# A change to a kernel

A Trainium2 kernel in raw Bass. Each change is traced through the code before it is run; then its result is given, and at the end why.

## The inputs

From the reference program:

~~~python
D_MODEL = 1024
BATCH = 1
SEQ = 1024
DEPTH = 1
DEC_BATCH = 1
DEC_SEQ = 512
PAST_LEN = 128
HEAD_DIM = 64
DIFF_HEADS = 4
DIFF_QK_DIM = HEAD_DIM
DIFF_V_DIM = 2 * HEAD_DIM
GQA_HEADS = 8
GQA_KV_HEADS = 2
GQA_GROUP = GQA_HEADS // GQA_KV_HEADS
DIFF_WIDTH = DIFF_HEADS * DIFF_V_DIM
GQA_WIDTH = GQA_HEADS * HEAD_DIM
MIX_WIDTH = DIFF_WIDTH + GQA_WIDTH
COL_SIZES = (DIFF_HEADS * 2 * DIFF_QK_DIM,
             DIFF_HEADS * 2 * DIFF_QK_DIM,
             DIFF_HEADS * DIFF_V_DIM,
             GQA_HEADS * HEAD_DIM,
             GQA_KV_HEADS * HEAD_DIM,
             GQA_KV_HEADS * HEAD_DIM)
IN_COLS = sum(COL_SIZES)
SPLITS = [int(v) for v in np.cumsum(COL_SIZES)[:-1]]
ROPE_THETA = 500000.0
PARTIAL_ROPE_DIM = HEAD_DIM // 4
AXIAL_THETA = 10000.0
GRID_W = 64
Q_BLOCK = 128
N_MEM = 256
XATTN_HEADS = 4
XATTN_HEAD_DIM = D_MODEL // XATTN_HEADS
D_FF = 2816
CONV_WIDTH = 3
EPS = 1e-6
kernel_name = "hybrid_diff_gqa2d_memxattn_convffn_encoder"
def setup_inputs(seed: int = 0) -> dict:
    key = jax.random.key(seed)
    ks = jax.random.split(key, 26)
    f32 = jnp.float32
    def nrm(k, shape, scale):
        return jax.random.normal(k, shape, f32) * scale
    def gain(k, shape):
        return 1.0 + 0.02 * jax.random.normal(k, shape, f32)
    L = DEPTH
    return {
        "x_prompt": nrm(ks[0], (BATCH, SEQ, D_MODEL), 1.0),
        "x_sample": nrm(ks[1], (DEC_BATCH, DEC_SEQ, D_MODEL), 1.0),
        "mem_prompt": nrm(ks[2], (BATCH, N_MEM, D_MODEL), 1.0),
        "mem_sample": nrm(ks[3], (DEC_BATCH, N_MEM, D_MODEL), 1.0),
        "norm_mix_g": gain(ks[4], (L, D_MODEL)),
        "w_in": nrm(ks[5], (L, D_MODEL, IN_COLS), D_MODEL ** -0.5),
        "lambda_q1": nrm(ks[6], (L, DIFF_QK_DIM), 0.1),
        "lambda_k1": nrm(ks[7], (L, DIFF_QK_DIM), 0.1),
        "lambda_q2": nrm(ks[8], (L, DIFF_QK_DIM), 0.1),
        "lambda_k2": nrm(ks[9], (L, DIFF_QK_DIM), 0.1),
        "diff_subln_g": gain(ks[10], (L, DIFF_V_DIM)),
        "gqa_q_norm_g": gain(ks[11], (L, HEAD_DIM)),
        "gqa_k_norm_g": gain(ks[12], (L, HEAD_DIM)),
        "w_out": nrm(ks[13], (L, MIX_WIDTH, D_MODEL), MIX_WIDTH ** -0.5),
        "norm_xattn_g": gain(ks[14], (L, D_MODEL)),
        "norm_mem_g": gain(ks[15], (L, D_MODEL)),
        "w_xq": nrm(ks[16], (L, D_MODEL, D_MODEL), D_MODEL ** -0.5),
        "w_xkv": nrm(ks[17], (L, D_MODEL, 2 * D_MODEL), D_MODEL ** -0.5),
        "w_xo": nrm(ks[18], (L, D_MODEL, D_MODEL), D_MODEL ** -0.5),
        "norm_ffn_g": gain(ks[19], (L, D_MODEL)),
        "w_up": nrm(ks[20], (L, D_MODEL, 2 * D_FF), D_MODEL ** -0.5),
        "conv_w": nrm(ks[21], (L, CONV_WIDTH, 2 * D_FF), 0.5),
        "conv_b": nrm(ks[22], (L, 2 * D_FF), 0.02),
        "w_down": nrm(ks[23], (L, D_FF, D_MODEL), D_FF ** -0.5),
        "final_norm_g": gain(ks[24], (D_MODEL,)),
    }
def setup_inputs(seed=0):
    import zlib
    import numpy as np
    out = dict(_drawn_inputs(seed))
    spreads = {}
    factors = {'norm_mix_g': 2.926,
     'lambda_q1': 3.896,
     'lambda_k2': 8.0,
     'diff_subln_g': 4.718,
     'gqa_q_norm_g': 8.0,
     'gqa_k_norm_g': 8.0,
     'norm_xattn_g': 8.0,
     'norm_mem_g': 8.0,
     'norm_ffn_g': 5.308,
     'conv_b': 4.883,
     'final_norm_g': 2.858}
    for name, (base, spread) in spreads.items():
        noise = np.random.default_rng([zlib.crc32(name.encode()), seed]).standard_normal(out[name].shape)
        drawn = base * np.exp(spread * noise) if base else spread * noise
        out[name] = __import__('jax').numpy.asarray(drawn.astype(out[name].dtype))
    for name, factor in factors.items():
        out[name] = (out[name] * factor).astype(out[name].dtype)
    return out
~~~

## The kernel

This version passes the check below. Parts that the changes do not touch are left out, as marked.

~~~python
from contextlib import ExitStack
import numpy as np
import concourse.bass as bass
from concourse import mybir
F32 = mybir.dt.float32
F32R = mybir.dt.float32r
ALU = mybir.AluOpType
ACT = mybir.ActivationFunctionType
AX = mybir.AxisListType
P = 128
D = 1024
KT = D // P
SEQS = (1024, 512)
TOK = sum(SEQS)
NT = TOK // P
SEGS = [(0, 1024), (1024, 512)]
# ... lines 17 to 19 left out
HD = 64
# ... lines 21 to 36 left out
assert LAMBDA_INIT > 0.19 and NT == 12
# ... lines 38 to 54 left out
class RowNorm:
# ... lines 56 to 90 left out
    def pe_turn(self, pe, t):
# ... lines 92 to 94 left out
        for k in range(KT):
# ... lines 96 to 98 left out
    def act_hi(self, act, t):
        act.wait_ge(self.turned, t + 1)
        self.nc.scalar.copy(self.h_hi[:, :, t * P:(t + 1) * P],
                            self.psum[:, t % 2, :].rearrange("p (k c) -> p k c", k=KT)).then_inc(self.hi_done, 1)
    def dve_lo(self, dve, t):
        dve.wait_ge(self.hi_done, t + 1)
        self.nc.vector.tensor_tensor(self.h_lo[:, :, t * P:(t + 1) * P],
                                     self.psum[:, t % 2, :].rearrange("p (k c) -> p k c", k=KT),
# ... lines 107 to 150 left out
def memory_phase(nc, w_xkv, key_scratch, value_scratch, passed, h_hi, h_lo):
    with ExitStack() as ctx:
        sb = lambda n, s, d=F32: ctx.enter_context(nc.sbuf_tensor(f"mem_{n}", s, d))
        signals = []
        def sem(n):
            signals.append(ctx.enter_context(nc.semaphore(f"mem_{n}")))
            return signals[-1]
        SL = 2
        stage = sb("stage", [P, SL, KT, X_HD])
        w_hi, w_lo = sb("w_hi", [P, SL, KT, X_HD], F32R), sb("w_lo", [P, SL, KT, X_HD], F32R)
        res = sb("res", [P, 2, BANK])
        acc = ctx.enter_context(nc.psum_tensor("mem_acc", [P, 2, BANK], F32))
        stage_loaded = [sem(f"stage_loaded{s}") for s in range(SL)]
        hi_split, w_split = sem("hi_split"), sem("w_split")
        acc_done, res_done = sem("acc_done"), sem("res_done")
        stored = [sem(f"stored{s}") for s in range(2)]
        w_view = w_xkv.rearrange("(k p) n -> p k n", p=P)
        OUTS = 2 + MT
        block = ctx.enter_context(nc.Block())
        @block.sync
        def _(sp):
            for s in signals:
                sp.sem_inc(s, 1)
            with nc.sync.Fori(0, X_HEADS) as h:
                for s in range(SL):
                    sp.wait_ge(w_split, 1 + h * SL)
                    sp.dma_start(stage[:, s, :, :], w_view[:, :, bass.ds(h * X_HD + s * D, X_HD)]).then_inc(stage_loaded[s], 16)
        @block.gpsimd
        def _(pool):
            with nc.gpsimd.Fori(0, X_HEADS) as h:
                for s in range(SL):
                    pool.wait_ge(stage_loaded[s], 1 + h * 16 + 16)
                    pool.wait_ge(acc_done, 1 + h * OUTS)
                    pool.sem_inc(passed, 1)
                    nc.gpsimd.tensor_scalar(w_hi[:, s, :, :], stage[:, s, :, :], 1.0, 1.0, ALU.mult, ALU.mult).then_inc(hi_split, 1)
                    pool.wait_ge(hi_split, 1 + h * SL + s + 1)
                    nc.gpsimd.tensor_tensor(w_lo[:, s, :, :], stage[:, s, :, :], f32(w_hi[:, s, :, :]),
                                            ALU.subtract).then_inc(w_split, 1)
        @block.tensor
        def _(pe):
            with nc.tensor.Fori(0, X_HEADS) as h:
                for o in range(OUTS):
                    s = 0 if o < 2 else 1
                    pe.wait_ge(w_split, 1 + h * SL + s + 1)
                    pe.wait_ge(res_done, 1 + h * OUTS + max(o - 1, 0))
                    for k in range(KT):
                        if o < 2:
                            wh, wl = (w[:, 0, k, o * P:(o + 1) * P] for w in (w_hi, w_lo))
                            mh, ml = (m[:, k, 0:MEM_TOK] for m in (h_hi, h_lo))
                            trio = [(wh, mh), (wh, ml), (wl, mh)]
                            out = acc[:, o % 2, :]
                        else:
                            mh, ml = (m[:, k, (o - 2) * P:(o - 1) * P] for m in (h_hi, h_lo))
                            wh, wl = (w[:, 1, k, :] for w in (w_hi, w_lo))
                            trio = [(mh, wh), (mh, wl), (ml, wh)]
                            out = acc[:, o % 2, 0:X_HD]
                        for j, (a, b) in enumerate(trio):
                            ins = nc.tensor.matmul(out, a, b, start=(k == 0 and j == 0), stop=(k == KT - 1 and j == 2))
                    ins.then_inc(acc_done, 1)
        @block.scalar
        def _(act):
            with nc.scalar.Fori(0, X_HEADS) as h:
                for o in range(OUTS):
                    w = MEM_TOK if o < 2 else X_HD
                    act.wait_ge(acc_done, 1 + h * OUTS + o + 1)
                    act.wait_ge(stored[o % 2], 1 + h * 16 * (OUTS // 2) + 16 * (o // 2))
                    nc.scalar.copy(res[:, o % 2, 0:w], acc[:, o % 2, 0:w]).then_inc(res_done, 1)
                    act.wait_ge(res_done, 1 + h * OUTS + o + 1)
                    if o < 2:
                        act.dma_start(key_scratch[bass.ds(h * X_HD + o * P, P), :], res[:, o % 2, :]).then_inc(stored[o % 2], 16)
                    else:
                        act.dma_start(value_scratch[(o - 2) * P:(o - 1) * P, bass.ds(h * X_HD, X_HD)],
                                      res[:, o % 2, 0:X_HD]).then_inc(stored[o % 2], 16)
            for s in range(2):
                act.wait_ge(stored[s], 1 + 16 * X_HEADS * OUTS // 2)
def projection_steps(tiles):
    step = lambda kind, i: dict(kind=kind, tile=tiles[i])
    out = []
    for i in range(len(tiles) + 2):
        for sub in range(4):
            group = [dict(kind="proj", tile=tiles[i], sub=sub)] if i < len(tiles) else []
            if sub == 3 and i < len(tiles):
                group += [step("nat", i)]
            if 1 <= i <= len(tiles):
                group += [step(k, i - 1) for k in (("vmean",), (), ("vnorm",), ())[sub]]
            out.append(group)
# ... lines 237 to 326 stand in the diff
    UNITS = DIFF_HEADS if diff else GQA_GROUPS
    QV = 2 if diff else 4
    KV = 2 if diff else 1
    VEC = QV + KV
    VW = P if diff else HD
    V0 = VEC * HD
    SPT = 2 if diff else 1
    HEADS = 1 if diff else 4
    RING_KINDS = ("turn", "qkturn", "sumsq", "spread") if diff else ("turn", "qkturn")
    prologue = flat(projection_steps(range(SEQS[0] // P)))
    RING0 = count_ring(prologue, RING_KINDS)
    pairs, body_steps = unit_steps(HEADS, SPT, True)
    RING = count_ring(body_steps, RING_KINDS)
    _, last_steps = unit_steps(HEADS, SPT, False)
    count_ring(last_steps, RING_KINDS)
    assert RING0 % 2 == 0 and RING % 2 == 0
    count = lambda k: sum(s["kind"] == k for s in body_steps)
    NSC, NTURN, NPAIR = count("score"), count("turn"), len(pairs)
    LOADS = 3
    with ExitStack() as ctx:
        sb = lambda n, s, d=F32: ctx.enter_context(nc.sbuf_tensor(f"{kind}_{n}", s, d))
        signals = []
        def sem(n):
            signals.append(nc.alloc_semaphore(f"{kind}_{n}"))
            sems.append(signals[-1])
            return signals[-1]
        ps = lambda n, s: ctx.enter_context(nc.psum_tensor(f"{kind}_{n}", s, F32))
        stage = sb("stage", [P, 2, UNIT])
        w_hi, w_lo = sb("w_hi", [P, KT, UNIT], F32R), sb("w_lo", [P, KT, UNIT], F32R)
        nat = sb("nat", [P, 3, UNIT])
        stack = sb("stack", [P, VEC, TOK], F32R)
        k_lo = sb("k_lo", [P, KV, TOK], F32R)
        v_hi = sb("v_hi", [P, NT, P], F32R)
        v_lo = sb("v_lo", [P, NT, P], F32R) if diff else None
        prob = sb("prob", [P, 4, 1024])
        pt_hi, pt_lo = sb("pt_hi", [P, 2, BANK], F32R), sb("pt_lo", [P, 2, BANK], F32R)
        mixed = sb("mixed", [P, 2, 2 * P])
        max_neg, row_sum, inv = sb("max_neg", [P, 4]), sb("row_sum", [P, 4]), sb("inv", [P, 4])
        RW = 16 if diff else HD
        cos_t, sin_t = sb("cos", [P, NT, RW]), sb("sin", [P, NT, RW])
        rot_a, rot_b = sb("rot_a", [P, VEC, RW]), sb("rot_b", [P, VEC, RW])
        if diff:
            ones = sb("ones", [P, P])
            sq, ms = sb("sq", [P, 2 * P]), sb("ms", [P, 4])
            lam_in, lam, sub_gain = sb("lam_in", [P, 4, HD]), sb("lam", [P, 4]), sb("sub_gain", [P, 2])
        else:
            low_half = sb("low_half", [HD, 2 * P])
            gains = sb("gains", [P, VEC, HD])
            vstat, vrstd = sb("vstat", [P, 2, 8]), sb("vrstd", [P, 2, 8])
        ps_s = ps("scores", [P, 2, 1024])
        ps_t = ps("turn", [P, 2, BANK])
        ps_p = ps("proj", [P, BANK])
        ps_o = ps("acc", [P, BANK])
        stage_loaded = [sem(f"stage_loaded{s}") for s in range(2)]
        whi_done, w_split = sem("whi_done"), sem("w_split")
        ones_made, const_loaded = sem("ones_made"), sem("const_loaded")
        lam_sums, lam_exps = sem("lam_sums"), sem("lam_exps")
        proj_done, nat_filled, mean_done, vrstd_done = sem("proj_done"), sem("nat_filled"), sem("mean_done"), sem("vrstd_done")
        dve_chain, nat_ready, vhi_done, v_done = sem("dve_chain"), sem("nat_ready"), sem("vhi_done"), sem("v_done")
        qk_turned, stack_done = sem("qk_turned"), sem("stack_done")
        score_done, max_done, exp_done = sem("score_done"), sem("max_done"), sem("exp_done")
        inv_done, scaled, prob_done = sem("inv_done"), sem("scaled"), sem("prob_done")
        turned, pthi_done, mix_done = sem("turned"), sem("pthi_done"), sem("mix_done")
        ring_done = sem("ring_done")
        copied, sq_done, sumsq_done, rstd_done = sem("copied"), sem("sq_done"), sem("sumsq_done"), sem("rstd_done")
        diag_done, spread_done, out_done = sem("diag_done"), sem("spread_done"), sem("out_done")
        stored = [sem(f"stored{s}") for s in range(2)]
        w_view = w_in.rearrange("(k p) n -> p k n", p=P)
        N_CONST = 2 + (5 if diff else VEC)
        def q_blocks(slot):
            q = ps_t[:, slot, 0:QV * HD].rearrange("p (v c) -> p v c", c=P)
            return [q[h * HD:(h + 1) * HD, :, :] for h in range(2)]
        def k_block(slot, v):
            return ps_t[v * HD:(v + 1) * HD, slot, QV * HD:QV * HD + P]
        def ring_of(steps, kind_, pair):
            return next(s["ring"] for s in steps if s["kind"] == kind_ and s["pair"] == pair)
        def ring_of_turn(steps, n):
            return next(s["ring"] for s in steps if s["kind"] == "turn" and s["n"] == n)
        def units(eng, run):
            run(0, 0, prologue)
# ... lines 407 to 415 left out
        def _(sp):
            for s in signals:
                sp.sem_inc(s, 1)
            def load(u, k, first):
                if not (first and k < 2):
                    sp.wait_ge(w_split, 1 + u * KT + k - 1)
                for c0, width, at in ((DQ0, P, 0), (DK0, P, P), (DV0, P, 2 * P)) if diff else \
                        ((GQ0, 4 * HD, 0), (GK0, HD, 4 * HD), (GV0, HD, 5 * HD)):
                    sp.dma_start(stage[:, k % 2, at:at + width],
                                 w_view[:, k, bass.ds(u * width + c0, width)]).then_inc(stage_loaded[k % 2], 16)
            def finished(u, ring, steps, j):
                return (ring_done, 1 + ring + ring_of(steps, "spread", j) + 1) if diff else (out_done, 1 + u * NPAIR + j + 1)
            def run(u, ring, steps):
                for s in steps:
                    if s["kind"] == "wsplit":
                        load(u + 1, s["k"], False)
                    elif s["kind"] == "finish":
                        j = s["pair"]
                        seg, head, q = pairs[j]
                        t0 = SEGS[seg][0] + q * P
                        sp.wait_ge(*finished(u, ring, steps, j))
# ... lines 437 to 443 left out
            for k in range(KT):
# ... lines 445 to 449 left out
        def _(pool):
            def split(u, k):
                pool.wait_ge(stage_loaded[k % 2], 1 + u * (16 * LOADS * KT // 2) + 16 * LOADS * (k // 2 + 1))
                pool.wait_ge(proj_done, 1 + u * NT)
                pool.sem_inc(passed, 1)
                nc.gpsimd.tensor_scalar(w_hi[:, k, :], stage[:, k % 2, :], 1.0, 1.0, ALU.mult, ALU.mult).then_inc(whi_done, 1)
                pool.wait_ge(whi_done, 1 + u * KT + k + 1)
                nc.gpsimd.tensor_tensor(w_lo[:, k, :], stage[:, k % 2, :], f32(w_hi[:, k, :]),
                                        ALU.subtract).then_inc(w_split, 1)
            def run(u, ring, steps):
                for s in steps:
# ... lines 461 to 467 left out
                    elif s["kind"] == "vnorm":
# ... lines 469 to 474 left out
                        lo = v_lo[:, t % NT, :] if diff else v_hi[:, t % NT, HD:P]
                        nc.gpsimd.tensor_tensor(lo, v, f32(v_hi[:, t % NT, 0:VW]), ALU.subtract).then_inc(v_done, 1)
                    elif s["kind"] == "after" and s["m"] == 0:
                        n, S = s["n"], SEGS[pairs[s["pair"]][0]][1]
# ... lines 479 to 483 left out
                    elif s["kind"] == "wsplit":
                        split(u + 1, s["k"])
                    elif s["kind"] == "mean" and diff:
                        pool.wait_ge(ring_done, 1 + ring + ring_of(steps, "sumsq", s["pair"]) + 1)
# ... lines 488 to 490 left out
            for k in range(KT):
                split(0, k)
            units(nc.gpsimd, run)
        @block.tensor
        def _(pe):
            def run(u, ring, steps):
                def ring_slot(s):
                    if s["ring"] >= 2 or steps is not prologue:
                        pe.wait_ge(ring_done, 1 + ring + s["ring"] - 1)
                    return s["ring"] % 2
                for s in steps:
                    if s["kind"] == "proj":
                        t, sub = s["tile"], s["sub"]
                        if sub == 0:
                            pe.wait_ge(nat_filled, 1 + u * NT + t)
                        for k in (2 * sub, 2 * sub + 1):
                            if t % NT == 0:
                                pe.wait_ge(w_split, 1 + (u + t // NT) * KT + k + 1)
                            hh, hl = (h[:, k, (t % NT) * P:(t % NT + 1) * P] for h in (h_hi, h_lo))
                            for j, (a, b) in enumerate(((hh, w_hi), (hh, w_lo), (hl, w_hi))):
                                ins = nc.tensor.matmul(ps_p[:, 0:UNIT], a, b[:, k, :],
                                                       start=(k == 0 and j == 0), stop=(k == KT - 1 and j == 2))
                        if sub == 3:
                            ins.then_inc(proj_done, 1)
                        continue
                    if s["kind"] == "qkturn":
# ... lines 517 to 523 left out
                        continue
                    if s["kind"] not in ("score", "turn", "mix", "sumsq", "spread"):
                        continue
                    j = s["pair"]
                    seg, head, q = pairs[j]
                    t0, S = SEGS[seg]
                    if s["kind"] == "score":
# ... lines 531 to 534 left out
                        if n == 0:
                            pe.wait_ge(ring_done, 1 + ring)
                        elif seg == 1 and pairs[j - 1][0] == 0 and s["qt"] == 0 and s["m"] == 0:
                            done = max(x["ring"] for x in steps if x["kind"] == "qkturn" and x["tile"] < NT) + 1
                            pe.wait_ge(ring_done, 1 + ring + done)
# ... lines 540 to 543 left out
                        qcols = stack[:, qv, t0 + (q + s["qt"]) * P:t0 + (q + s["qt"] + 1) * P]
# ... lines 545 to 550 left out
                    elif s["kind"] == "turn":
# ... lines 552 to 557 left out
                        for kk in range(2):
                            for qt in range(2):
                                keys = slice((2 * c + kk) * P, (2 * c + kk + 1) * P)
                                ins = nc.tensor.transpose(ps_t[:, slot, kk * 2 * P + qt * P:kk * 2 * P + (qt + 1) * P],
                                                          prob[:, (2 * j + qt) % 4, keys], ident[:, :])
                        ins.then_inc(turned, 1)
                    elif s["kind"] == "mix":
                        n, c = s["n"], s["c"]
                        pe.wait_ge(ring_done, 1 + ring + ring_of_turn(steps, n) + 1)
                        if c == 0:
                            pe.wait_ge(copied if diff else out_done, 1 + u * NPAIR + j)
                            pe.wait_ge(v_done, 1 + u * NT + (SEQS[0] // P if seg == 0 else NT))
                        out = ps_o[:, 0:2 * P]
                        for kk in range(2):
# ... lines 572 to 574 left out
                            for i, (v, p) in enumerate(trio):
                                ins = nc.tensor.matmul(out, v[:, vt, :], p, start=(c == 0 and kk == 0 and i == 0),
                                                       stop=(s["last"] and kk == 1 and i == len(trio) - 1))
                        ins.then_inc(mix_done, 1)
                    elif s["kind"] == "sumsq" and diff:
# ... lines 580 to 583 left out
                        for qt in range(2):
                            ins = nc.tensor.matmul(ps_t[:, slot, qt:qt + 1], sq[:, qt * P:(qt + 1) * P],
                                                   ones[:, 0:1], start=True, stop=True)
                        ins.then_inc(sumsq_done, 1)
                    elif s["kind"] == "spread" and diff:
# ... lines 589 to 594 left out
        def _(act):
            def run(u, ring, steps):
                for s in steps:
# ... lines 598 to 608 left out
                    elif s["kind"] == "qkhi":
                        t, slot = s["tile"], s["ring"] % 2
                        act.wait_ge(qk_turned, 1 + u * NT + t + 1)
                        tile = slice(t % NT * P, (t % NT + 1) * P)
                        for side, src in enumerate(q_blocks(slot)):
# ... lines 614 to 618 left out
                    elif s["kind"] == "exp":
                        n, j = s["n"], s["pair"]
                        S = SEGS[pairs[j][0]][1]
# ... lines 622 to 624 left out
                        if s["m"] == 0 and g % 2 == 0 and g >= 4:
                            done = max(x["n"] for x in steps if x["kind"] == "turn" and x["pair"] == j - 2) + 1
# ... lines 627 to 630 left out
                    elif s["kind"] == "hi":
                        n, slot = s["n"], s["ring"] % 2
# ... lines 633 to 635 left out
                    elif s["kind"] == "out":
                        j = s["pair"]
# ... lines 638 to 647 left out
            if diff:
                loads = [(lam_in[:, n, :], v.partition_broadcast(P)) for n, v in enumerate(extra[:4])]
                loads += [(sub_gain[:, 0:1], extra[4].rearrange("(p a) -> p a", a=1))]
            else:
                loads = [(gains[:, v, :], extra[v // QV].partition_broadcast(P)) for v in range(VEC)]
# ... lines 653 to 659 left out
        def _(dve):
# ... lines 661 to 675 left out
            def split_qk(u, s):
                t, slot = s["tile"], s["ring"] % 2
                tile = slice(t % NT * P, (t % NT + 1) * P)
                dve.wait_ge(stack_done, 1 + u * NT + t + 1)
                for side, src in enumerate(q_blocks(slot)):
                    hi = f32(stack[side * HD:(side + 1) * HD, side:QV:2, tile])
                    nc.vector.tensor_tensor(stack[(1 - side) * HD:(2 - side) * HD, side:QV:2, tile], src, hi, ALU.subtract)
                for v in range(KV):
                    src = k_block(slot, v)
                    hi = f32(stack[v * HD:(v + 1) * HD, QV + v, tile])
                    for side in range(2):
                        ins = nc.vector.tensor_tensor(k_lo[side * HD:(side + 1) * HD, v, tile], src, hi, ALU.subtract)
# ... lines 688 to 706 left out
            def after_score(u, s, chain):
                n, S = s["n"], SEGS[pairs[s["pair"]][0]][1]
# ... lines 709 to 720 left out
            def chained(steps):
                return sum(VMEAN if s["kind"] == "vmean" else VNORM if s["kind"] == "vnorm" else
                           AFTER if s["kind"] == "after" and s["m"] == 1 else 0 for s in steps)
            def run(u, ring, steps):
                chain = CHAIN0 if steps is prologue else CHAIN0 + chained(prologue) + u * chained(body_steps)
                for s in steps:
                    j = s.get("pair")
# ... lines 728 to 730 left out
                    elif s["kind"] == "vnorm":
# ... lines 732 to 738 left out
                    elif s["kind"] == "qklo":
                        split_qk(u, s)
                    elif s["kind"] == "max":
                        n, S = s["n"], SEGS[pairs[j][0]][1]
# ... lines 743 to 745 left out
                    elif s["kind"] == "after":
# ... lines 747 to 749 left out
                    elif s["kind"] == "lo":
                        n, slot = s["n"], s["ring"] % 2
# ... lines 752 to 754 left out
                    elif s["kind"] == "sumsq" and diff:
                        dve.wait_ge(sumsq_done, 1 + u * NPAIR + j + 1)
                        nc.vector.tensor_scalar(ms[:, 0:2], ps_t[:, s["ring"] % 2, 0:2], 1.0 / P, EPS, ALU.mult,
                                                ALU.add).then_inc(ring_done, 1)
                    elif s["kind"] == "diag" and diff:
                        dve.wait_ge(rstd_done, 1 + u * NPAIR + j + 1)
                        for qt in range(2):
                            ins = nc.vector.tensor_scalar(sq[:, qt * P:(qt + 1) * P], ident[:, :], ms[:, 2 + qt:3 + qt],
                                                          None, ALU.mult)
                        ins.then_inc(diag_done, 1)
                    elif s["kind"] == "spread" and diff:
                        dve.wait_ge(spread_done, 1 + u * NPAIR + j + 1)
                        nc.vector.scalar_tensor_tensor(mixed[:, j % 2, :], mixed[:, j % 2, :], sub_gain[:, 1:2],
                                                       ps_t[:, s["ring"] % 2, 0:2 * P], ALU.mult, ALU.mult).then_inc(ring_done, 1)
                    elif s["kind"] == "out" and not diff:
# ... lines 770 to 792 left out
def out_phase(nc, tag, w, mix_scratch, x_rows, y_rows, gain, ident, half, h_hi, h_lo):
    with ExitStack() as ctx:
# ... lines 795 to 797 left out
        w_hi, w_lo = sb("w_hi", [P, KT, D], F32R), sb("w_lo", [P, KT, D], F32R)
        mix_in, x_in = sb("mix_in", [P, 2, KT, P]), sb("x_in", [P, 3, D])
        acc = ctx.enter_context(nc.psum_tensor(f"{tag}_acc", [P, 2, D], F32))
        turn = ctx.enter_context(nc.psum_tensor(f"{tag}_turn", [P, 2, D], F32))
# ... lines 802 to 807 left out
        norm = RowNorm(nc, ctx, tag, ident, half, h_hi, h_lo, turn, lambda t: x_in[:, t % 3, :])
# ... lines 809 to 811 left out
        def _(sp):
# ... lines 813 to 829 left out
            for k in range(2, KT):
# ... lines 831 to 839 left out
        def _(pool):
            for k in range(KT):
# ... lines 842 to 849 left out
        def _(pe):
            for t in range(NT + 1):
                if t < NT:
# ... lines 853 to 855 left out
                    for k in range(KT):
# ... lines 857 to 859 left out
                        for c in range(D // BANK):
                            cols = slice(c * BANK, (c + 1) * BANK)
                            for j, (a, b) in enumerate(((hh, w_hi), (hh, w_lo), (hl, w_hi))):
                                ins = nc.tensor.matmul(acc[:, t % 2, cols], a, b[:, k, cols],
                                                       start=(k == 0 and j == 0), stop=(k == KT - 1 and j == 2))
# ... lines 865 to 899 left out
def cross_phase(nc, w_xq, key_scratch, value_scratch, ident, passed, h_hi, h_lo, mix_scratch):
# ... lines 901 to 904 left out
    with ExitStack() as ctx:
        sb = lambda n, s, d=F32: ctx.enter_context(nc.sbuf_tensor(f"x_{n}", s, d))
        signals = []
        def sem(n):
            signals.append(ctx.enter_context(nc.semaphore(f"x_{n}")))
            return signals[-1]
        stage = sb("stage", [P, EB, KT, P])
        w_hi, w_lo = sb("w_hi", [P, EB, KT, P], F32R), sb("w_lo", [P, EB, KT, P], F32R)
# ... lines 913 to 931 left out
        steps = []
        for i in range(NT + 5):
            if i < NT:
                steps.append(("score", i))
            if 3 <= i < NT + 3:
                steps.append(("turn", i - 3))
            if i >= 8 and (i - 8) % TPC == 0:
                steps.append(("mix", (i - 8) // TPC))
        assert [s[1] for s in steps if s[0] == "mix"] == list(range(CH))
# ... lines 941 to 952 left out
        def _(pool):
            with nc.gpsimd.Fori(0, X_HEADS) as h:
                parts = [(stage[:, e, :, :], w_hi[:, e, :, :], w_lo[:, e, :, :]) for e in range(EB)]
                parts += [(k_in[:, :, :], k_hi[:, :, :], k_lo[:, :, :]), (v_in[:, :, :], v_hi[:, :, :], v_lo[:, :, :])]
                for n, (raw, hi, lo) in enumerate(parts):
# ... lines 958 to 964 left out
                    nc.gpsimd.tensor_scalar(hi, raw, 1.0, 1.0, ALU.mult, ALU.mult).then_inc(whi_done, 1)
                    pool.wait_ge(whi_done, 1 + h * 4 + n + 1)
                    nc.gpsimd.tensor_tensor(lo, raw, f32(hi), ALU.subtract).then_inc(w_split if n < EB else kv_split, 1)
        @block.tensor
        def _(pe):
            with nc.tensor.Fori(0, X_HEADS) as h:
                for e in range(EB):
                    pe.wait_ge(w_split, 1 + h * EB + e + 1)
                    for c in range(CH):
# ... lines 974 to 978 left out
                        for k in range(KT):
                            hh, hl = (x[:, k, c * BANK:(c + 1) * BANK] for x in (h_hi, h_lo))
                            wh, wl = w_hi[:, e, k, :], w_lo[:, e, k, :]
                            for j, (a, b) in enumerate(((wh, hh), (wh, hl), (wl, hh))):
                                ins = nc.tensor.matmul(ps_o[:, n % 2, :], a, b, start=(k == 0 and j == 0),
                                                       stop=(k == KT - 1 and j == 2))
# ... lines 985 to 987 left out
                for kind, n in steps:
                    if kind == "score":
                        pe.wait_ge(exp_done, 1 + h * NT + max(n - 3, 0))
                        m0 = 0 if n * P < SEQS[0] else N_MEM
                        for e in range(EB):
                            qh, ql = (q[:, e, n * P:(n + 1) * P] for q in (q_hi, q_lo))
                            kh, kl = (k[:, e, m0:m0 + N_MEM] for k in (k_hi, k_lo))
                            for j, (a, b) in enumerate(((qh, kh), (qh, kl), (ql, kh))):
# ... lines 996 to 998 left out
                    elif kind == "turn":
# ... lines 1000 to 1005 left out
                    else:
                        pe.wait_ge(ptlo_done, 1 + h * CH + n + 1)
                        m0 = 0 if n * BANK < SEQS[0] else 2
                        for e in range(EB):
                            o = n * EB + e
                            pe.wait_ge(res_done, 1 + h * NQ + max(o - 1, 0))
                            for m in range(2):
                                vh, vl = (v[:, m0 + m, e * P:(e + 1) * P] for v in (v_hi, v_lo))
                                ph, pl = (p[:, n % 2, m, :] for p in (pt_hi, pt_lo))
                                for j, (a, b) in enumerate(((vh, ph), (vh, pl), (vl, ph))):
# ... lines 1016 to 1019 left out
        def _(act):
            with nc.scalar.Fori(0, X_HEADS) as h:
# ... lines 1022 to 1026 left out
                for kind, n in steps:
                    if kind == "score":
# ... lines 1029 to 1033 left out
                    elif kind == "turn" and n % TPC == TPC - 1:
# ... lines 1035 to 1038 left out
                    elif kind == "mix":
# ... lines 1040 to 1050 left out
        def _(dve):
            with nc.vector.Fori(0, X_HEADS) as h:
# ... lines 1053 to 1065 left out
                for kind, n in steps:
                    if kind == "score":
# ... lines 1068 to 1074 left out
                    elif kind == "turn" and n % TPC == TPC - 1:
# ... lines 1076 to 1079 left out
def ffn_phase(nc, x, x_rows, w_up, conv_w, conv_b, w_down, ident, passed, h_hi, h_lo):
    CH = TOK // BANK
    UPS = 2 * CH * KT
    DOWNS = NT * (D // BANK)
    LEAD = 16
    with ExitStack() as ctx:
# ... lines 1086 to 1101 left out
        def groups(eng, body, first=0):
# ... lines 1103 to 1106 left out
        def woven(with_down):
            out, n = [], 0
            for i in range(UPS):
                out.append(("up", i // (CH * KT), i // KT % CH, i % KT))
                if with_down and i >= LEAD:
                    while n < DOWNS and n * (UPS - LEAD) < (i - LEAD + 1) * DOWNS:
                        out.append(("down", n, 0, 0))
# ... lines 1114 to 1117 left out
        def _(sp):
            def load(i, s, first):
                if not first:
                    sp.wait_ge(w_split[s], i)
                if s < 2:
                    sp.dma_start(stage[:, s, :].rearrange("p (k c) -> p k c", k=KT),
# ... lines 1124 to 1126 left out
            def body(i, first, last):
                load(i, 1, first)
                if not last:
# ... lines 1130 to 1138 left out
            groups(nc.sync, body)
        @block.gpsimd
        def _(pool):
            def split(i, s, n_hi, first):
                pool.wait_ge(stage_loaded[s], i * 16 + 16)
                if not first:
                    if s < 2:
                        pool.wait_ge(up_done, i * 2 + s - 1)
                    else:
                        pool.wait_ge(down_done, i * DOWNS)
                pool.sem_inc(passed, 1)
                nc.gpsimd.tensor_scalar(w_hi[:, s, :], stage[:, s, :], 1.0, 1.0, ALU.mult, ALU.mult).then_inc(whi_done, 1)
                pool.wait_ge(whi_done, n_hi)
                nc.gpsimd.tensor_tensor(w_lo[:, s, :], stage[:, s, :], f32(w_hi[:, s, :]),
                                        ALU.subtract).then_inc(w_split[s], 1)
            def body(i, first, last):
                split(i, 1, i * 3 + 2, first)
                if not last:
                    split(i + 1, 0, i * 3 + 3, False)
                    split(i, 2, i * 3 + 4, first)
                else:
                    split(i, 2, i * 3 + 3, first)
            split(0, 0, 1, True)
            groups(nc.gpsimd, body)
        @block.tensor
        def _(pe):
            def down(i, n):
# ... lines 1166 to 1172 left out
                for j, (a, b) in enumerate(((gh, wh), (gh, wl), (gl, wh))):
                    ins = nc.tensor.matmul(ps_d[:, n % 2, :], a, b, start=j == 0, stop=j == 2)
                ins.then_inc(down_done, 1)
            def body(i, first, last):
                for kind, a, c, k in woven(not first):
                    if kind == "down":
                        down(i - 1, a)
                        continue
# ... lines 1181 to 1186 left out
                    for j, (l, r) in enumerate(((wh, hh), (wh, hl), (wl, hh))):
                        ins = nc.tensor.matmul(ps_u[:, a, c * BANK:(c + 1) * BANK], l, r, start=(k == 0 and j == 0),
                                               stop=(k == KT - 1 and j == 2))
                    if c == CH - 1 and k == KT - 1:
# ... lines 1191 to 1197 left out
            groups(nc.tensor, body)
# ... lines 1199 to 1201 left out
        def _(act):
            def body(i, first, last):
# ... lines 1204 to 1214 left out
            groups(nc.scalar, body)
        @block.vector
        def _(dve):
            shifts = []
            for s0, S in SEGS:
                shifts.append((0, slice(s0 + 1, s0 + S), slice(s0, s0 + S - 1)))
                shifts.append((2, slice(s0, s0 + S - 1), slice(s0 + 1, s0 + S)))
            def conv_part(i, s, n):
# ... lines 1223 to 1231 left out
                elif n == 3:
# ... lines 1233 to 1237 left out
            def body(i, first, last):
# ... lines 1239 to 1241 left out
                for kind, a, c, k in woven(not first):
# ... lines 1243 to 1246 left out
                    elif a == 0 and c == CH - 1 and k == KT - 1:
# ... lines 1248 to 1262 left out
            groups(nc.vector, body)
# ... lines 1264 to 1266 left out
def final_phase(nc, x, gain, y_rows, half):
    with ExitStack() as ctx:
# ... lines 1269 to 1294 left out
        def _(dve):
            def mean(t):
                dve.wait_ge(sum_done, t + 1)
                nc.vector.tensor_scalar(stat[:, t, 0:1], stat[:, t, 0:1], 1.0 / D, EPS, ALU.mult, ALU.add).then_inc(mean_done, 1)
            mean(0)
            for t in range(NT):
                if t + 1 < NT:
                    mean(t + 1)
# ... lines 1303 to 1307 left out
def build(nc, a):
# ... lines 1309 to 1323 left out
    with ExitStack() as ctx:
        ident, half, passed = make_constants(nc, ctx)
        with ExitStack() as hctx:
            h_hi = hctx.enter_context(nc.sbuf_tensor("h_hi", [P, KT, TOK], F32R))
            h_lo = hctx.enter_context(nc.sbuf_tensor("h_lo", [P, KT, TOK], F32R))
# ... lines 1329 to 1367 left out
def kernel(**inputs):
# ... lines 1369 to 1372 left out
    for name, value in {**inputs, **rope_tables()}.items():
# ... lines 1374 to 1376 left out
    for name, s in (("prompt", SEQS[0]), ("sample", SEQS[1])):
# ... lines 1378 to 1381 left out
~~~

## The check

Each version is built for the chip and then run in the instruction-level simulator with its race detector on. The run must end, and the outputs must be finite and agree with the reference within bounds. A version can fail by a data race, a semaphore race, a deadlock, NaN or inf, wrong values, a read of memory that it has not written, or a refusal by the build. The simulator fills memory that was never written with NaN and refuses most reads of bytes that still belong to an earlier tile.

## Change 1, to the kernel above

~~~diff
--- before.py
+++ after.py
@@ -237,90 +237,78 @@
             if sub == 1 and i >= 2:
                 out.append([step(k, i - 2) for k in ("qkturn", "qkhi", "qklo")])
     return [g for g in out if g]
-def weave(a, b):
-    out, i, j = [], 0, 0
-    while i < len(a) or j < len(b):
-        if j >= len(b) or (i < len(a) and i * len(b) <= j * len(a)):
-            out.append(a[i])
-            i += 1
-        else:
-            out.append(b[j])
-            j += 1
-    return out
+def beside(steps, groups):
+    out, in_use, g = [], 0, 0
+    for i, s in enumerate(steps):
+        while g < len(groups) and g * len(steps) < i * len(groups) and not (in_use and groups[g][0]["kind"] == "qkturn"):
+            out += groups[g]
+            g += 1
+        out.append(s)
+        in_use += {"turn": 1, "lo": -1}.get(s["kind"], 0)
+    return out + flat(groups[g:])
 def flat(groups):
     return [dict(s) for g in groups for s in g]
-ROUNDS = {
-    (1, 4): ("score0 turn0 max0 hi0 lo0 mix3' out'", "score1 turn1 hi1 exp0 mix0 max1 lo1",
-             "after0 turn2 hi2 exp1 mix1 lo2", "after1 turn3 hi3 mix2 lo3 finish'"),
-    (1, 2): ("score0 turn0 max0 hi0 lo0 mix1' out'", "score1 turn1 hi1 exp0 mix0 max1 lo1",
-             "after0 exp1 finish'", "after1"),
-    (2, 4): ("score0 mix3' out' max0 after3' exp0", "score1 turn0 hi0 max1 lo0 after0 exp1",
-             "sumsq' mean'", "score2 turn1 hi1 mix0 lo1 max2 after1 exp2",
-             "diag' score3 turn2 hi2 mix1 lo2 max3 after2 exp3", "turn3 hi3 mix2 lo3", "spread' finish'"),
-    (2, 2): ("score0 mix1' out' max0 after3' exp0", "score1 turn0 hi0 max1 lo0 after0 exp1",
-             "sumsq' mean'", "score2 turn1 hi1 mix0 lo1 max2 after1 exp2",
-             "diag' score3 max3 after2 exp3", "spread' finish'"),
+ROUND = {
+    1: "score0 turn2'' max0 hi2'' mix1'' turn3'' lo2'' after1' hi3'' exp0 mix2'' lo3'' "
+       "score1 turn0' max1 hi0' mix3'' out'' turn1' lo0' after0 hi1' exp1 mix0' lo1' finish''",
+    2: "score3' mix0'' mix1'' turn2'' after2' max3' exp3' hi2'' score0 turn3'' max0 after3' lo2'' exp0 hi3'' lo3'' "
+       "diag''' "
+       "score1 mix2'' mix3'' spread''' finish''' out'' turn0' after0 max1 exp1 hi0' score2 turn1' max2 after1 lo0' exp2 hi1' lo1' "
+       "sumsq'' mean''",
 }
 def unit_steps(heads, scores_per_tile, more):
     pairs = [(seg, h, q) for seg in range(2) for h in range(heads) for q in range(0, SEGS[seg][1] // P, 2)]
     n_prompt = sum(seg == 0 for seg, _, _ in pairs)
     t_prompt = SEQS[0] // P
-    chunks_of = lambda j: SEGS[pairs[j][0]][1] // (2 * P)
-    first_turn = [sum(chunks_of(i) for i in range(j)) for j in range(len(pairs))]
+    chunks_of = [SEGS[seg][1] // (2 * P) for seg, _, _ in pairs]
+    first_turn = [sum(chunks_of[:j]) for j in range(len(pairs))]
     per_pair = 2 * scores_per_tile
     rounds = []
-    for j in range(len(pairs) + 2):
-        at = min(max(j - 1, 0), len(pairs) - 1)
-        groups = []
-        for text in ROUNDS[scores_per_tile, chunks_of(at)]:
-            group = []
-            for word in text.split():
-                before = word.endswith("'")
-                word = word.rstrip("'")
-                kind, i = word.rstrip("0123456789"), int(word.lstrip("abcdefghijklmnopqrstuvwxyz") or 0)
-                if kind in ("score", "max", "exp", "after"):
-                    pair = j - 1 if before else j
-                    more_ = dict(n=pair * per_pair + i, qt=i // scores_per_tile, m=i % scores_per_tile)
-                elif kind in ("turn", "hi", "lo", "mix"):
-                    pair = j - 2 if before else j - 1
-                    if not 0 <= pair < len(pairs):
-                        continue
-                    c = chunks_of(pair) - 1 if before else i
-                    more_ = dict(n=first_turn[pair] + c, c=c, last=c == chunks_of(pair) - 1)
-                else:
-                    pair = j - 2
-                    more_ = dict(n=first_turn[pair] + chunks_of(pair) - 1) if pair >= 0 and kind == "out" else {}
-                if 0 <= pair < len(pairs):
-                    group.append(dict(kind=kind, pair=pair, **more_))
-            if group:
-                groups.append(group)
-        rounds.append(groups)
+    for j in range(len(pairs) + (2 if scores_per_tile == 1 else 3)):
+        steps = []
+        for word in ROUND[scores_per_tile].split():
+            pair = j - word.count("'")
+            kind = word.rstrip("'0123456789")
+            i = int(word.rstrip("'")[len(kind):] or 0)
+            if not 0 <= pair < len(pairs):
+                continue
+            step = dict(kind=kind, pair=pair)
+            if kind in ("score", "max", "exp", "after"):
+                step.update(n=pair * per_pair + i, qt=i // scores_per_tile, m=i % scores_per_tile)
+            elif kind in ("turn", "hi", "lo", "mix"):
+                if i >= chunks_of[pair]:
+                    continue
+                step.update(n=first_turn[pair] + i, c=i, last=i == chunks_of[pair] - 1)
+            elif kind == "out":
+                step.update(n=first_turn[pair] + chunks_of[pair] - 1)
+            steps.append(step)
+        rounds.append(steps)
     early = max(3, n_prompt // 2)
-    beside = {}
-    sample = projection_steps(range(t_prompt, NT))
-    for r in range(early):
-        beside[r] = sample[len(sample) * r // early:len(sample) * (r + 1) // early]
+    extra = [[] for _ in rounds]
+    def spread_over(groups, among):
+        for i, r in enumerate(among):
+            extra[r] = groups[len(groups) * i // len(among):len(groups) * (i + 1) // len(among)]
+    spread_over(projection_steps(range(t_prompt, NT)), range(early))
     if more:
-        splits = [[dict(kind="wsplit", k=k)] for k in range(KT)]
-        late = range(early, n_prompt + 1)
-        for i, r in enumerate(late):
-            beside[r] = splits[KT * i // len(late):KT * (i + 1) // len(late)]
+        spread_over([[dict(kind="wsplit", k=k)] for k in range(KT)], range(early, n_prompt + 1))
         ahead = projection_steps([NT + t for t in range(t_prompt)])
-        late = range(n_prompt + 1, len(rounds))
-        for i, r in enumerate(late):
-            beside[r] = ahead[len(ahead) * i // len(late):len(ahead) * (i + 1) // len(late)]
+        spread_over(ahead[3:], range(n_prompt + 2, len(rounds)))
+        extra[n_prompt + 1] = ahead[:3]
     steps = []
-    for r, round_ in enumerate(rounds):
-        steps += flat(weave(round_, beside.get(r, [])))
+    for round_, groups in zip(rounds, extra):
+        steps += beside(round_, groups)
+    if more:
+        at = lambda **want: max(i for i, s in enumerate(steps) if all(s.get(k) == v for k, v in want.items()))
+        assert at(kind="mix", pair=n_prompt - 1) < at(kind="proj", tile=NT, sub=3)
     return pairs, steps
 def count_ring(steps, kinds):
-    n = 0
+    n, taken = 0, {}
     for s in steps:
         if s["kind"] in kinds:
-            s["ring"] = n
+            taken[s["kind"], s.get("n")] = s["ring"] = n
             n += 1
         elif s["kind"] in ("hi", "lo", "qkhi", "qklo"):
-            s["ring"] = n - 1
+            s["ring"] = taken["turn" if s["kind"] in ("hi", "lo") else "qkturn", s.get("n")]
     return n
 def mixer_phase(nc, sems, kind, w_in, tables, extra, ident, half, passed, h_hi, h_lo, mix_scratch):
     diff = kind == "diff"
~~~

### Trace

1. Hunks in order.
- `weave` becomes `beside`. It places projection or `wsplit` groups whole among the round's steps, and holds a group whose first kind is `qkturn` while `in_use` is nonzero.
- `ROUNDS` becomes `ROUND`. Primes now count pairs back, and the order of every score, turn, mix and out step moves. Buffers behind it: `ps_s`, `ps_t`, `ps_o`, `prob`, `pt_hi`, `pt_lo`, `sq`, `ms`, `mixed`.
- `unit_steps` has one more round for diff, and `ahead[:3]` goes to round `n_prompt + 1`, with an assert.
- `count_ring` looks up the ring of `hi`/`lo` by `n` and that of `qkhi`/`qklo` by the latest `qkturn`.
No tensor, shape or engine instruction changes, so space and operand rules are untouched.

2. Parsing. `"score3'"` gives kind `score`, i 3, pair j-1. `"diag'''"` gives kind `diag`, and `int('' or 0)` is 0. Diff has heads 1, so 4 prompt and 2 sample pairs, `chunks_of` = [4,4,4,4,2,2] and 9 rounds. GQA has 16 + 8 pairs and 26 rounds. Every pair still gets all its steps: diff pair 5 has `diag'''`, `spread'''` and `finish'''` in round 8, and GQA pair 23 has `finish''` in round 25. Words with i >= 2 drop out for sample pairs.

3. Ring parity, `assert RING0 % 2 == 0 and RING % 2 == 0`. The prologue has 8 `qkturn`. The diff body has 20 turns + 12 qkturn + 6 sumsq + 6 spread = 44. The GQA body has 80 + 12 = 92. The assert holds.

4. Does `ring_done` rise in ring order? PE takes a slot after `ring_done` reaches `1 + ring + s["ring"] - 1`, so everything up to r-2 is released. DVE releases at `lo`, `qklo`, `sumsq` and `spread`. In GQA, turn2'', turn3'', lo2'', lo3'' give `in_use` 1, 2, 1, 0; then turn0', turn1', lo0', lo1' do the same. A qkturn group enters only at 0, and whole, so `qklo` comes before the next turn's `lo`. In diff, `spread'''` follows lo3'' and `sumsq''` follows lo1', both at `in_use` 0. Release order equals ring order, and `taken["turn", n]` gives hi2'' the slot of turn2'' even after turn3'' has been issued. The key for qk is `("qkturn", None)`, the last one taken, which is its own group's.

5. Could a queue wait on a later step? `mix` waits for its own turn's release. GQA mix0' stands after lo0', and mix1'' in the next round after lo1'. GQA mix2'' stands after lo2'', and mix3'' after lo3''. Diff mixes 0'' and 1'' follow the previous round's lo1', and 2'' and 3'' follow lo3''. For `ps_o`, mix c=0 of pair p needs `copied`/`out_done` of p-1: GQA out'' precedes mix0', and diff out'' precedes the next round's mix0''. Each visible wait points backwards in the list, so no cycle is seen.

6. The `pt_hi`/`pt_lo` pair: the split of turn n reuses the slot of n-2, so mix n-2 must be behind it. GQA: turn2'' after mix0', turn3'' after mix1'', turn0' after mix2'', turn1' after mix3''. Diff: turn2'' after mix0'' and mix1'', turn0' after mix2'' and mix3''. Where the older pair has two chunks, turn0' needs its mix 0, issued earlier. Even if `hi` waits on `turned` alone, PE issues mix n-2 before turn n, and the Trainium skill's TensorE page says matmuls complete in program order.

7. `prob[:, (2 * j + qt) % 4]`: exp0 of pair j reuses pair j-2's slots. The printed `done` is the last turn of `j - 2` plus one. Diff turn3'' precedes exp0, and so does GQA's, so the wait can be met. turn0' reads pair j-1 after after3' (diff) or after1' (GQA).

8. `ps_s`, two slots. Diff score 4j+1 reuses 4j-1, whose after3' is earlier; score2 follows exp0; score3' follows after1; score0 of the next pair follows exp2. GQA score0 follows the previous exp0. The reuse waits are in left-out lines 540 to 543, but their targets all lie behind.

9. `w_hi` and projections. In diff, sample projections fill rounds 0 to 2, splits rounds 3 and 4, ahead rounds 5 to 8. `split` waits `proj_done` at `1 + u * NT` with u+1, which is the 12 projections of unit u, done after round 2. Ahead proj of tile 12 waits `w_split`, with splits in rounds 3 and 4. SP loads sit at the same steps as the splits.

10. `v_hi[:, t % NT, :]`: next unit's tile 12 overwrites tile 0. The last prompt mix is in round 5 for diff (17 for GQA). `ahead[:3]` is sub 0, 1, 2; sub 3, which raises `proj_done`, is in round 6 (18). The assert holds, and matmul completion order puts the mix before `proj_done`. `stack` tiles 0 to 7 are rewritten after `qk_turned`, behind the last prompt score (diff score3' in round 4). First sample score: sample qkturns ended in round 2, so `done` is behind it.

11. `ms`: DVE `sumsq` of pair p follows its own `diag` of p-1, which waited `rstd_done`, so the Pool read of the old `ms` is over. Pool `mean` of p waits the ring of sumsq p, after DVE's diag p-1. Clean.

12. `sq` is the delicate buffer. `diag` writes it, PE `spread` reads it, and ACT `out` presumably writes the next squares (`sq_done`). Formerly spread of p-1 preceded the last mix of p on PE, so a wait on `mix_done` alone would have covered it. Now mix3'' precedes `spread'''`, so `mix_done` no longer implies that spread p-1 has read `sq`. Only a wait such as `spread_done` in `out` would order it. Lines 638 to 647 are left out, so this stays open. The list order `spread''' finish''' out''` is at least correct for such a wait, and it cannot deadlock.

13. `mixed[:, j % 2, :]`: out of p reuses p-2. Its `finish` came one round earlier, so a `stored` wait can be met. Spread p-1 works on the other half. Closed.

14. Counts: `chained` sums kinds over the whole list, and the order inside does not change the total. For DVE `after` against `max`, after0 needs exp0, earlier on ACT. The four-column statistics are reused at distance 4, while the new order shifts steps by about one.

15. Weighing. The ring order, the waits, the assert and the reuse distances hold on printed lines. The riskiest new access is the `sq` write in `out''` beside PE's `spread'''`. No printed line closes it; if the hidden lines lean on `mix_done`, a data race comes first. The riskiest access that is closed is the `v_hi` overwrite, by the mix/proj assert together with matmul completion order. The forecast is a pass, with a race as the main alternative.

Verdict before the run: it passes the check (chance of passing: 68 in 100).

### Result

The version passed the check.

## Why change 1 passed

A near version failed with a data race:

~~~text
PsumBankConflict: PSUM bank conflict (core 0): DVE READ(diff_turn) and the earlier PE WRITE(diff_turn) both use PSUM bank 5, partitions 0-31, and nothing orders them: the earlier instruction is PE instruction #1008 and engine DVE is only synchronized with PE instructions through #1004.
Prior Instruction I-1981 :  PE Matmult out=[dt.float32@diff_turn_set+896:[[1024, 128], [1, 128]]] in=[dt.float32@ident_set:[[128, 128], [1, 128]], dt.float32@diff_prob_set+1408:[[4096, 128], [1, 128]]] start_tensor_calc=True stop_tensor_calc=True is_transpose=True tile_size=(128, 128) tile_position=(0, 0)  update:S[diff_turned]++1
[cut]
~~~

From that version to this one:

~~~diff
--- before.py
+++ after.py
@@ -303,11 +303,11 @@
     return pairs, steps
 def count_ring(steps, kinds):
-    n = 0
+    n, taken = 0, {}
     for s in steps:
         if s["kind"] in kinds:
-            s["ring"] = n
+            taken[s["kind"], s.get("n")] = s["ring"] = n
             n += 1
         elif s["kind"] in ("hi", "lo", "qkhi", "qklo"):
-            s["ring"] = n - 1
+            s["ring"] = taken["turn" if s["kind"] in ("hi", "lo") else "qkturn", s.get("n")]
     return n
 def mixer_phase(nc, sems, kind, w_in, tables, extra, ident, half, passed, h_hi, h_lo, mix_scratch):
~~~

The round texts now issue a turn before the previous turn's `lo`: `turn0' after0 max1 exp1 hi0' score2 turn1' max2 after1 lo0'`. The correction must read the slot its own turn filled. `s["ring"] = taken["turn" if s["kind"] in ("hi", "lo") else "qkturn", s.get("n")]` finds it by `n`.

The near version kept `s["ring"] = n - 1`, the latest slot handed out. There `lo0'` took the slot of `turn1'`. The message fits: `diff_turn_set+896` is 512 + 384, slot 1 with `kk` 1 and `qt` 1. `diff_prob_set+1408` is 1024 + 384, `prob` slot 1, key block 3, so chunk 1. PE #1008 is thus the last of `turn1'`'s four transposes. #1004 is likely the last matmul of `score2`, reached through `max2`. The message does not name the DVE instruction; likely it is `lo0'`.

In the older passing kernel every `lo` stood before the next turn, and woven projection groups were whole, so `n - 1` was right there.

Deciding rule: the PSUM page's no simultaneous access by two engines to one bank × quadrant, which the message also enforces. In-order release keeps it for reuse: `ring_done` rises in ring order because the round texts place the `lo` steps in the order of their turns, with `sumsq` and `spread` only where no turn is open, and `beside` holds `qkturn` while `in_use` is nonzero.

On a chip. No chip run of this version is shown, and a pass in the simulator leaves that open.

The trace in hindsight. The forecast was right. Step 4 decided it: release order equals ring order, and the ring is looked up by `n`. One clause there is false: "gives hi2'' the slot of turn2'' even after turn3'' has been issued". In both texts `hi2''` precedes `turn3''`; the step that comes after it is `lo2''`, and likewise `lo0'` after `turn1'`.

Step 2 also says too much with "Words with i >= 2 drop out for sample pairs". The test `if i >= chunks_of[pair]` stands only under `turn`, `hi`, `lo` and `mix`, so the diff sample pairs keep `score2`, `score3'` and their `max`, `exp` and `after` steps. The verdict does not rest on it.

The other counts recompute: 44 and 92 ring steps, 9 and 26 rounds.

The pass settles step 12's doubt about `sq` for the simulator only; which left-out wait orders it is not printed. Steps 7, 8, 11 and 14 also rested partly on left-out lines.

To carry over. When a reordering lets a producer run ahead of the previous item's consumer, check that each consumer finds its buffer slot by item and not by "last one allocated", and that slots are still released in allocation order.
